# A change to a kernel

A Trainium2 kernel in Tile. Each change is traced through the code before it is run; then its result is given, and at the end why.

## The inputs

From the reference program:

~~~python
D_MODEL = 1024
BATCH = 1
SEQ = 2048
DEPTH = 1
GRID_W = 64
CTX_LEN = 256
N_MIXERS = 3
MIX_SHORTCONV = 0
MIX_HYENA = 1
MIX_ATTN = 2
CONV_W = 3
EPS = 1e-6
HY_ORDER = 2
HY_EMB = 33
HY_BANDS = (HY_EMB - 1) // 2
HY_FILTER_HIDDEN = 64
HY_FAST_DECAY = 0.3
HY_SLOW_DECAY = 1.5
HY_TARGET = 1e-2
HEAD_DIM = 128
N_Q_HEADS = D_MODEL // HEAD_DIM
N_KV_HEADS = 2
Q_PER_KV = N_Q_HEADS // N_KV_HEADS
AXIS_DIM = HEAD_DIM // 2
ROPE_THETA = 10000.0
Q_BLOCK = 128
N_EXPERTS = 16
EC_CAPACITY_FACTOR = 2
D_EXPERT = D_MODEL
kernel_name = "hybrid_conv_hyena_gqa_ec_moe_dit"
_drawn_inputs = setup_inputs
def setup_inputs(seed: int = 0) -> dict:
    key = jax.random.key(seed)
    ks = iter(jax.random.split(key, 40))
    D, F = D_MODEL, D_EXPERT
    nA, nB, nC = (len(_layers_of(k)) for k in range(N_MIXERS))
    QKV = (N_Q_HEADS + 2 * N_KV_HEADS) * HEAD_DIM
    def nrm(shape, s):
        return jax.random.normal(next(ks), shape, jnp.float32) * s
    return {
        "x": nrm((BATCH, SEQ, D), 1.0),
        "c": nrm((BATCH, D), 1.0),
        "ctx": nrm((BATCH, CTX_LEN, D), 1.0),
        "c_ctx": nrm((D,), 1.0),
        "ada_w": nrm((DEPTH, D, 6 * D), 0.5 * D ** -0.5),
        "ada_b": nrm((DEPTH, 6 * D), 0.01),
        "norm_g": 1.0 + nrm((DEPTH, 2, D), 0.02),
        "sc_w_in": nrm((nA, D, 3 * D), D ** -0.5),
        "sc_conv": nrm((nA, CONV_W, D), CONV_W ** -0.5),
        "sc_w_out": nrm((nA, D, D), D ** -0.5),
        "hy_w_in": nrm((nB, D, (HY_ORDER + 1) * D), D ** -0.5),
        "hy_conv": nrm((nB, CONV_W, (HY_ORDER + 1) * D), CONV_W ** -0.5),
        "hy_f_w1": nrm((nB, HY_EMB, HY_FILTER_HIDDEN), HY_EMB ** -0.5),
        "hy_f_b1": nrm((nB, HY_FILTER_HIDDEN), 0.02),
        "hy_f_w2": nrm((nB, HY_FILTER_HIDDEN, HY_FILTER_HIDDEN), HY_FILTER_HIDDEN ** -0.5),
        "hy_f_b2": nrm((nB, HY_FILTER_HIDDEN), 0.02),
        "hy_f_w3": nrm((nB, HY_FILTER_HIDDEN, 2 * HY_ORDER * D), HY_FILTER_HIDDEN ** -0.5),
        "hy_sin_freq": 1.0 + nrm((nB, HY_FILTER_HIDDEN), 0.02),
        "hy_skip": nrm((nB, HY_ORDER, D), 1.0),
        "hy_w_out": nrm((nB, D, D), D ** -0.5),
        "at_w_qkv": nrm((nC, D, QKV), D ** -0.5),
        "at_q_g": 1.0 + nrm((nC, HEAD_DIM), 0.02),
        "at_k_g": 1.0 + nrm((nC, HEAD_DIM), 0.02),
        "at_w_o": nrm((nC, N_Q_HEADS * HEAD_DIM, D), (N_Q_HEADS * HEAD_DIM) ** -0.5),
        "moe_router": nrm((DEPTH, D, N_EXPERTS), D ** -0.5),
        "moe_w_gate": nrm((DEPTH, N_EXPERTS, D, F), D ** -0.5),
        "moe_w_up": nrm((DEPTH, N_EXPERTS, D, F), D ** -0.5),
        "moe_w_down": nrm((DEPTH, N_EXPERTS, F, D), F ** -0.5),
    }
def setup_inputs(seed=0):
    import zlib
    import numpy as np
    out = dict(_drawn_inputs(seed))
    spreads = {}
    factors = {'ada_b': 3.664, 'norm_g': 4.03}
    for name, (base, spread) in spreads.items():
        noise = np.random.default_rng([zlib.crc32(name.encode()), seed]).standard_normal(out[name].shape)
        drawn = base * np.exp(spread * noise) if base else spread * noise
        out[name] = jnp.asarray(drawn.astype(out[name].dtype))
    for name, factor in factors.items():
        out[name] = (out[name] * factor).astype(out[name].dtype)
    return out
~~~

## The kernel

This version passes the check below. Parts that the changes do not touch are left out, as marked.

~~~python
from contextlib import ExitStack
import concourse.bass as bass
import concourse.tile as tile
from concourse import mybir
from concourse._compat import with_exitstack
F32 = mybir.dt.float32
F32R = mybir.dt.float32r
BF = mybir.dt.bfloat16
I32 = mybir.dt.int32
U16 = mybir.dt.uint16
AF = mybir.ActivationFunctionType
ALU = mybir.AluOpType
AX = mybir.AxisListType
PSUM = bass.MemoryType.PSUM
P = 128
D = 1024
L = 2048
E = 16
CAP = 256
KD = D // P
NB = L // P
NQ = 4
QT = L // NQ
EPS = 1e-6
LOW = 14
N_HI = 8
N_LO = 7
NF = 2
FEW = 21
LOW_FEW = 13
# ... lines 31 to 36 stand in the diff
def block_kernel(ctx: ExitStack, tc, x, c, ada_w, ada_b, norm_g, w_in, conv, w_out, router, wg, wu, wd, out):
    nc = tc.nc
    ctx.enter_context(tc.manual_schedule())
    consts = ctx.enter_context(tc.tile_pool(name="consts", bufs=1))
    wpool = ctx.enter_context(tc.tile_pool(name="weights", bufs=1))
    mm = ctx.enter_context(tc.tile_pool(name="mm", bufs=6, space=PSUM))
    tp = ctx.enter_context(tc.tile_pool(name="tp", bufs=2, space=PSUM))
    small = ctx.enter_context(tc.tile_pool(name="small", bufs=2))
    n_raw, n_split = 3, 8
# ... lines 46 to 51 stand in the diff
    nc.vector.tensor_scalar(identf, jp, 0.0, None, op0=ALU.is_equal)
    ones_f = consts.tile([P, P], F32, name="ones_f")
    nc.vector.memset(ones_f, 1.0)
    spacer = consts.tile([1, 1], F32, name="spacer")
    mhalf = consts.tile([P, 1], F32, name="mhalf")
    nc.gpsimd.memset(mhalf, -0.5)
    def row_cols(name, parts, eng=nc.sync):
        t = consts.tile([P, P], F32, name=name)
        nc.gpsimd.memset(t, 0.0)
        r = 0
        for src, offset, n in parts:
            eng.dma_start(t[r:r + n], dram(src, offset, [[P, n], [1, P]]))
            r += n
        return t, r
    def to_cols(name, t, r):
        pt = tp.tile([P, P], F32, name="prow", tag="tp")
        nc.tensor.transpose(pt, t, identf)
        cols = consts.tile([P, r], F32, name=name)
        nc.vector.tensor_copy(cols, pt[:, 0:r])
# ... lines 71 to 73 left out
    nc.scalar.activation(s_col, c_col, AF.Exp, scale=-1.0)
    nc.vector.tensor_scalar(s_col, s_col, 1.0, None, op0=ALU.add)
    nc.vector.reciprocal(s_col, s_col)
    nc.vector.tensor_mul(s_col, s_col, c_col)
    A1 = consts.tile([P, 8], F32, name="A1")
    sh1 = consts.tile([P, 8], F32, name="sh1")
    g2b = consts.tile([P, D], F32, name="g2b")
# ... lines 81 to 89 left out
    def constants(scratch):
        before = consts.tile([P, P], BF, name="before")
        nc.vector.tensor_scalar(before, jp, 0.0, None, op0=ALU.is_gt)
# ... lines 93 to 108 left out
        same, _ = group_of("same", 3, E - 1, [[1, E], [0, 8]])
        sameq, _ = group_of("sameq", 3, NF - 1, [[0, P // (8 * NF)], [1, NF], [0, 8]])
        rep, repf = group_of("rep", 5, 3, [[1, 4]])
        block, _ = group_of("block", 5, 3, [[1, 4], [0, 32]])
        tri = consts.tile([P, P], BF, name="tri")
        nc.vector.tensor_mul(tri, block.bitcast(F32), before)
        mult = consts.tile([P, 5], F32, name="mult")
        nc.gpsimd.iota(mult, pattern=[[4, 5]], base=1, channel_multiplier=0, allow_small_or_imprecise_dtypes=True)
        nc.vector.tensor_scalar(mult, mult, repf, None, op0=ALU.add)
        stepq = consts.tile([P, N_FEW[0] + N_FEW[1], 3], F32, name="stepq")
        biasq = consts.tile([P, N_FEW[0] + N_FEW[1], 2], F32, name="biasq")
        for i in range(N_FEW[0] + N_FEW[1]):
            lo = i >= N_FEW[0]
            unit = 1.0 if lo else float(1 << LOW_FEW)
            st = unit * float(FEW) ** (N_FEW[0] + lo * N_FEW[1] - 1 - i)
# ... lines 124 to 132 left out
        bias = consts.tile([P, N_HI + N_LO, 2], F32, name="bias")
        for i in range(N_HI + N_LO):
            st = (1 << LOW) * 4.0 ** (N_HI - 1 - i) if i < N_HI else 4.0 ** (N_HI + N_LO - 1 - i)
# ... lines 136 to 152 left out
    pieces, n_load, n_high, n_done = [], 6, 6, 6
    ws_of = {}
    def add_piece(src, offset, ap, shape):
        pieces.append((src, offset, ap, shape))
        return len(pieces) - 1
    raws, more = {}, []
    def depth():
        return n_raw + (2 if more else 0)
    load_by = [nc.sync]
    def load_piece(i):
        src, offset, ap, shape = pieces[i]
# ... lines 164 to 169 left out
        load_by[0].dma_start(t, dram(src, offset, ap))
        raws[i] = t
    load_end = [6]
    def load_to(i):
        nonlocal n_load
        while n_load <= min(i, len(pieces) - 1, load_end[0] - 1):
            load_piece(n_load)
            n_load += 1
    def split_high(i):
        nonlocal n_high
        while n_high <= min(i, len(pieces) - 1):
            load_to(n_high)
            t = wpool.tile([P, 2] + pieces[n_high][3], F32R, name="ws", tag="ws", bufs=n_split)
            nc.scalar.activation(t[:, 0], raws[n_high], AF.Copy)
            ws_of[n_high] = t
            n_high += 1
    def split_low(i, eng=None, part=0, n=1):
        nonlocal n_done
        split_high(i)
        t, raw = ws_of[i], raws[i]
        w = pieces[i][3][-1] // n
        s = slice(part * w, (part + 1) * w)
        (eng or nc.vector).tensor_sub(t[:, 1, ..., s], raw[..., s], t[:, 0, ..., s].bitcast(F32))
        if part == n - 1:
            raws.pop(i)
            n_done += 1
            load_to(i + depth())
    def split_to(i, eng=None):
        while n_done <= min(i, len(pieces) - 1):
# ... lines 199 to 208 stand in the diff
        for kk in range(KD // 2):
            for mm_ in (m if isinstance(m, tuple) else (m,)):
                w_moe[mm_, e, h, kk] = add_piece((wg, wu, wd)[mm_], (e * D + 2 * kk * P) * D + h * QT,
                                                 [[D, P], [P * D, 2], [1, QT]], [2, QT])
    for e in range(E + 1):
        for h in range(2):
            if e < E:
                add_moe((0, 1), e, h)
            if e:
                add_moe(2, e - 1, h)
    def rstd_of(src, junk, eng=None):
        ss = small.tile([P, 2], F32, name="ss", tag="ss", bufs=4)
        if eng:
            eng.scalar_tensor_tensor(junk, src, 1.0, src, op0=ALU.mult, op1=ALU.mult, accum_out=ss[:, 0:1])
        else:
            nc.scalar.activation(junk, src, AF.Square, accum_out=ss[:, 0:1])
        nc.gpsimd.tensor_scalar(ss[:, 1:2], ss[:, 0:1], 1.0 / D, EPS, op0=ALU.mult, op1=ALU.add)
        r = small.tile([P, 1], F32, name="rstd", tag="rstd", bufs=6)
        nc.gpsimd.tensor_tensor(r, ss[:, 1:2], mhalf, op=ALU.pow)
        return r
    def keys_of(tile_, pS, low):
        n = pS.shape[1]
# ... lines 231 to 237 left out
    def small_tile(name, bufs=2, n=1, dt=F32):
# ... lines 239 to 245 left out
    def search_few(scratch, keys, work):
# ... lines 247 to 249 left out
        for part in range(2):
# ... lines 251 to 256 left out
            for i in range(N_FEW[part]):
                it, last = first_it + i, i == N_FEW[part] - 1
                st = unit * float(FEW) ** (N_FEW[part] - 1 - i)
                cnt = small_tile("cntq", 2, 5)
                for j in (3, 4, 0, 1, 2):
                    hit = scratch(j, n)
                    if j < 3:
                        nc.vector.scalar_tensor_tensor(hit, key, neg, stepq[:, it, j:j + 1].to_broadcast([P, n]),
                                                       op0=ALU.add, op1=ALU.is_ge, accum_out=cnt[:, j:j + 1])
                    else:
                        with nc.allow_low_precision(reason="integers up to 256"):
                            nc.scalar.activation(hit, key, AF.Sign, bias=nb[:, j - 3:j - 2],
# ... lines 269 to 275 left out
                if not last:
                    nbase = small_tile("nbase", n=2)
                    nc.vector.tensor_scalar(nbase, biasq[:, it + 1], neg, None, op0=ALU.add)
# ... lines 279 to 281 left out
                if not last:
                    nb = small_tile("nb", n=2)
                    nc.vector.scalar_tensor_tensor(nb, hd[:, 20:21].to_broadcast([P, 2]), -st, nbase, op0=ALU.mult,
                                                   op1=ALU.add)
                nn = small_tile("neg", 4)
                nc.vector.tensor_scalar(nn, hd[:, 20:21], -st, neg, op0=ALU.mult, op1=ALU.add)
                neg = nn
            found.append(neg)
        return bits_of(*found)
    def spread(thr, pick_):
        pT = tp.tile([P, P], F32, name="pT", tag="tp")
        nc.tensor.transpose(pT, thr.to_broadcast([P, P]), identf)
# ... lines 294 to 320 stand in the diff
                nc.vector.tensor_scalar(t, t, r, None, op0=ALU.mult)
        pt_hl = {}
        def turn_x(q, k):
            pt = pt_hl[q, k] = tp.tile([P, QT], F32, name="pt", tag="tp")
            for b in range(4):
                nc.tensor.transpose(pt[:, b * P:(b + 1) * P], xq[q][b][:, k * P:(k + 1) * P], identf)
        def scale_x(q, k):
            pt, full = pt_hl.pop((q, k)), m2("full")
            t = hl[q, k] = hl_tile([P, 2, QT])
            nc.scalar.activation(t[:, 0], pt, AF.Identity, scale=A1[:, k:k + 1], bias=sh1[:, k:k + 1])
            nc.scalar.activation(full, pt, AF.Identity, scale=A1[:, k:k + 1], bias=sh1[:, k:k + 1])
            return full
        def low_x(q, k, full):
            nc.vector.tensor_sub(hl[q, k][:, 1], full, hl[q, k][:, 0].bitcast(F32))
        def to_hl(q, k):
            turn_x(q, k)
            low_x(q, k, scale_x(q, k))
        ada_t, ada_a = {}, {}
        groups = [(0, 2), (2, 2), (4, 2), (6, 2)]
        def load_ada_cols(g):
            k0, n = groups[g]
            ada_t[g] = []
            for r in range(0, KD, 2):
                t = hl_tile([P, 2, 2, n * P], F32)
                ada_t[g].append(t)
                for j in range(2):
                    nc.sync.dma_start(t[:, j], dram(ada_w, (r + j) * P * 6 * D + k0 * P,
                                                    [[6 * D, P], [D, 2], [1, n * P]]))
# ... lines 349 to 382 left out
        def in_mm(ps, q, W, k):
            t = hl[q, k]
            for m in range(3):
                wh, wl = W(k, m)
                nc.tensor.matmul(ps[m], wh, t[:, 0], start=(k == 0), stop=False)
                nc.tensor.matmul(ps[m], wl, t[:, 0], start=False, stop=False)
            for m in range(3):
                nc.tensor.matmul(ps[m], W(k, m)[0], t[:, 1], start=False, stop=(k == KD - 1))
        def in_out(ps, q, ct):
            pb, pc, pv = ps
            last = q == NQ - 1
            n = QT + 1 if last else QT
            cs = m2("cs")
            nc.scalar.activation(cs, pc, AF.Copy)
            u = m2("u", QT + 3)
            nc.gpsimd.tensor_copy(u[:, 0:2], carry[:, ct, 0:2])
            nc.vector.tensor_mul(u[:, 2:2 + QT], cs, pv)
            if last:
                nc.gpsimd.memset(u[:, QT + 2:QT + 3], 0.0)
            y = m2("y", QT + 1)
            nc.scalar.activation(y[:, 0:n], u[:, 1:1 + n], AF.Copy, scale=cw[1][:, ct:ct + 1])
            nc.vector.scalar_tensor_tensor(y[:, 0:n], u[:, 0:n], cw[0][:, ct:ct + 1], y[:, 0:n],
                                           op0=ALU.mult, op1=ALU.add)
            nc.vector.scalar_tensor_tensor(y[:, 0:n], u[:, 2:2 + n], cw[2][:, ct:ct + 1], y[:, 0:n],
                                           op0=ALU.mult, op1=ALU.add)
            nc.vector.tensor_mul(y[:, 1:n], y[:, 1:n], pb[:, 0:n - 1])
            t0 = q * QT
            if q:
                nc.gpsimd.tensor_mul(y[:, 0:1], y[:, 0:1], carry[:, ct, 2:3])
                nc.gpsimd.dma_start(vscr[:, ct, t0 - 1:t0 - 1 + n], y[:, 0:n])
            else:
                nc.gpsimd.dma_start(vscr[:, ct, 0:n - 1], y[:, 1:n])
            if not last:
                nc.gpsimd.tensor_copy(carry[:, ct, 0:2], u[:, QT:QT + 2])
# ... lines 417 to 428 stand in the diff
            else:
                nc.vector.scalar_tensor_tensor(ada_acc[g], t, s_col[:, k:k + 1], ada_acc[g], op0=ALU.mult, op1=ALU.add)
            if k == 0:
                bcast_load(dst, ada_b, g * D)
        def ada_end(g, dst):
            for h in range(2):
                pt = tp.tile([P, QT], F32, name="pt", tag="tp")
                nc.tensor.matmul(pt, ones_f, ada_acc[g][:, h * QT:(h + 1) * QT], start=True, stop=True)
                nc.vector.tensor_add(dst[:, h * QT:(h + 1) * QT], pt, dst[:, h * QT:(h + 1) * QT])
            if g == 4:
# ... lines 439 to 444 stand in the diff
        def W_chan(ps_, ct):
            if ps_ == 0 and ct < 2:
                return lambda k, m: tuple(w_pair[m, k // 4][:, j, k % 4, ct * P:(ct + 1) * P] for j in range(2))
            return lambda k, m: tuple(ws_of[w_chan[ps_, ct, m]][:, j, k] for j in range(2))
        def load_w(g):
            for m in range(3):
# ... lines 451 to 457 stand in the diff
            return w_pair[m, g // 2], w_raw[m, g // 2], slice(2 * (g % 2), 2 * (g % 2) + 2)
        def high_w(g, ms=range(3)):
            for m in ms:
                if g % 2 == 0:
                    w_pair[m, g // 2] = wpool.tile([P, 2, 4, 2 * P], F32R, name="ws", tag="ws", bufs=n_split)
                t, raw, s = part_w(g, m)
                nc.scalar.activation(t[:, 0, s], raw[:, s], AF.Copy)
# ... lines 465 to 467 left out
        def wake(n):
            t = mm.tile([P, QT], F32, name="pm", tag="mm")
            for i in range(n):
                nc.tensor.transpose(t[:, 0:P], xq[0][0][:, 0:P], identf)
        def mm_pair(i, k):
            in_mm(pair[i], 0, W_chan(0, i), k)
        load_x(0)
        load_ada_cols(0)
        load_w(0)
# ... lines 477 to 485 stand in the diff
        vcols = to_cols("v_col", vrow, nr)
        bsh_col, bsc_col, g0_col = vcols[:, 0:8], vcols[:, 8:16], vcols[:, 16:24]
        cw = [vcols[:, 24 + 8 * i:32 + 8 * i] for i in range(3)]
        A0 = consts.tile([P, 8], F32, name="A0")
        nc.vector.scalar_tensor_tensor(A0, bsc_col, 1.0, g0_col, op0=ALU.add, op1=ALU.mult)
        for r in range(3):
            ada_mm(0, ada_row(0, r), s_col[:, r:r + 1])
        turn_x(0, 0)
# ... lines 494 to 500 left out
        pair = [new_banks() for _ in range(2)]
        for g in range(4):
# ... lines 503 to 505 left out
            full = scale_x(0, k)
# ... lines 507 to 512 left out
            low_x(0, k, full)
            mm_pair(0, k)
            turn_x(0, k + 1)
            full = scale_x(0, k + 1)
            if more_g:
                ada_cols(g + 1, 1, 5)
            low_x(0, k + 1, full)
            mm_pair(1, k)
            if more_g:
                turn_x(0, k + 2)
# ... lines 523 to 529 stand in the diff
            if g < 2:
                load_ada_cols(g + 2)
                load_w(g + 2)
            if g == 1:
                load_x(1)
            if more_g:
                ada_sum(g + 1)
                low_w(g + 1, 0)
            else:
                in_out(pair[0], 0, 0)
                to_hl(1, 0)
            mm_pair(1, k + 1)
        to_hl(1, 1)
        to_hl(1, 2)
# ... lines 544 to 610 stand in the diff
            vl = hl_tile([P, KD, P])
# ... lines 612 to 617 stand in the diff
            w = ws_of[w_o[k]]
            for h in hs:
                if k == 0:
                    ps[h] = mm.tile([P, QT], F32, name="pm", tag="mm")
                nc.tensor.matmul(ps[h], vh[:, k], w[:, 0, half(h)], start=(k == 0), stop=False)
                nc.tensor.matmul(ps[h], vh[:, k], w[:, 1, half(h)], start=False, stop=False)
            for h in hs:
                nc.tensor.matmul(ps[h], vl[:, k], w[:, 0, half(h)], start=False, stop=(k == KD - 1))
        def out_res(tb, h, soon=None):
            if h == 0:
                u_of[tb] = b4("u")
                ss_of[tb] = small.tile([P, 4], F32, name="ss", tag="ss", bufs=4)
            xt, u, ss, s = xt_of[tb], u_of[tb], ss_of[tb], half(h)
            if soon:
                gA, xA = soon
                nc.vector.tensor_mul(u[:, s], ps_of[tb][h], gA)
                nc.vector.tensor_add(u[:, s], u[:, s], xA)
                router_t_high(tb, h)
                nc.vector.tensor_mul(gA, ps_of[tb][h], g1b[:, s])
                nc.vector.tensor_add(xt[:, s], gA, xt[:, s])
                nc.scalar.activation(junk[:, s], xt[:, s], AF.Square, accum_out=ss[:, h:h + 1])
                return
            nc.vector.tensor_mul(u[:, s], ps_of[tb][h], g1b[:, s])
            nc.vector.tensor_add(xt[:, s], u[:, s], xt[:, s])
            nc.scalar.activation(junk[:, s], xt[:, s], AF.Square, accum_out=ss[:, h:h + 1])
            nc.vector.tensor_mul(u[:, s], xt[:, s], A2b[:, s])
        def out_rms(tb):
            ss = ss_of.pop(tb)
# ... lines 646 to 654 left out
        def halves_out(tb, u, hs=slice(0, 2)):
# ... lines 656 to 665 left out
        def router_join(tb):
            tr = tr_of.pop(tb).rearrange("p (h k) t -> p h (k t)", h=2)
            full = hl_tile([P, KD, P], F32)
# ... lines 669 to 671 left out
            hi, lo = hT_[tb] = hl_tile([P, KD, P]), hl_tile([P, KD, P])
            nc.scalar.activation(hi, full, AF.Copy)
            return full
        def router_low(tb, full):
            hi, lo = hT_[tb]
            nc.vector.tensor_sub(lo, full, hi.bitcast(F32))
        u_last = []
        def out_h2(tb):
            xt, u = xt_of.pop(tb), u_of.pop(tb)
# ... lines 681 to 685 left out
        def router_t_high(tb, g):
# ... lines 687 to 689 left out
            pt = pt_of[tb, g] = tp.tile([P, 4, P], F32, name="pt", tag="tp")
# ... lines 691 to 699 left out
        def router_mm(tb, k0=0, k1=KD):
            if k0 == 0:
                pl_of[tb] = tp.tile([2 * E, P], F32, name="plt", tag="tp")
            pt = pl_of[tb]
# ... lines 704 to 737 left out
        def router_sum(tb):
            pl = tp.tile([P, E], F32, name="pl", tag="tp")
            nc.tensor.matmul(pl, pl_of[tb], fold[0:2 * E, 0], start=True, stop=True)
            pl_of[tb] = pl
        def router_sm(tb):
            pl = pl_of.pop(tb)
            sm = small.tile([P, 3], F32, name="sm", tag="sm", bufs=4)
            lg = small.tile([P, E], F32, name="lg", tag="lg", bufs=2)
            r = r_of.pop(tb)[1]
# ... lines 747 to 752 left out
            nc.scalar.activation(ex, lg, AF.Exp, bias=sm[:, 0:1], scale=-1.0, accum_out=sm[:, 1:2])
            nc.vector.reciprocal(sm[:, 2:3], sm[:, 1:2])
            a = affh[:, tb // 8, :, tb % 8]
            nc.vector.tensor_scalar(affq[:, :, tb // 8, :, tb % 8], ex[:, None, 0:NF].to_broadcast([P, 4, NF]),
                                    sm[:, 2:3], None, op0=ALU.mult)
            nc.vector.tensor_scalar(a, ex, sm[:, 2:3], None, op0=ALU.mult)
            ex_of[tb] = ex
        def router_gate(tb):
            a, ex = affh[:, tb // 8, :, tb % 8], ex_of.pop(tb)
            nc.gpsimd.tensor_copy(aux[:, :, tb, 2], a)
# ... lines 763 to 773 stand in the diff
            for g in range(2):
                pt = tp.tile([P, 4, P], F32, name="pt", tag="tp")
                for j in range(4):
                    nc.tensor.transpose(pt[:, j], sh2b[:, (4 * g + j) * P:(4 * g + j + 1) * P], identf)
                nc.scalar.activation(st[:, half(g)], pt.rearrange("p j t -> p (j t)"), AF.Copy)
            pl = tp.tile([P, E], F32, name="pl", tag="tp")
            for k in range(KD):
                nc.tensor.matmul(pl, st[:, k * P:(k + 1) * P], rt[:, k], start=(k == 0), stop=(k == KD - 1))
# ... lines 782 to 816 left out
        for tb in range(NB - 1):
# ... lines 818 to 828 left out
        tb = NB - 1
# ... lines 830 to 853 left out
        xt, u, r = xt_of[tb], u_of[tb], r_of_last[0]
        pS = tp.tile([P, P], F32, name="pS", tag="tp")
        nc.tensor.transpose(pS, affq.rearrange("p j h e c -> p (j h e c)"), identf)
        first = w_moe[0, 0, 0, 0]
# ... lines 858 to 871 left out
    route = ctx.enter_context(tc.tile_pool(name="route", bufs=1, reuse_waits="tile"))
    def search(key, base, unit, n):
        neg, nb = zero1, bias[:, base]
        for i in range(n):
            st = unit * 4.0 ** (n - 1 - i)
# ... lines 877 to 903 left out
    def slots(e0, n, T, name):
# ... lines 905 to 908 left out
        def blk(t):
# ... lines 910 to 913 left out
        rows = min(4, n) * 2 * NB
# ... lines 915 to 920 left out
        nc.vector.tensor_tensor(blk(slot), af, Tb, op=ALU.is_lt)
        yield
        prefix = tp.tile([P, n, 2, NB], F32, name="prefix", tag="tp")
        for g, t in enumerate(cols):
            o = prefix[:, 4 * g:4 * g + min(4, n)].rearrange("p e m b -> p (e m b)")
            nc.tensor.matmul(o, before, t, start=(g == 0), stop=False, skip_group_check=True)
            nc.tensor.matmul(o, count[:, g:g + 1].to_broadcast([rows, P]), tri[0:rows, 0:rows], start=False, stop=True,
                             skip_group_check=True)
# ... lines 929 to 941 left out
    for _ in slots(0, NF, T, "q"):
# ... lines 943 to 955 left out
    moe = ctx.enter_context(tc.tile_pool(name="moe", bufs=1, reuse_waits="tile"))
    out_rows = out.rearrange("b t d -> (b t) d")
    H = QT
# ... lines 959 to 992 left out
    def fetch(e, i, bank=None):
# ... lines 994 to 997 left out
        pt = (bank or tp).tile([P, 4, P], F32, name="pt", tag="mm" if bank else "tp")
# ... lines 999 to 1009 left out
    def join(e, s):
        tr = tr_of.pop((e, s)).rearrange("p (h k) t -> p h (k t)", h=2)
        full = moe.tile([P, KD * P], F32, name="full", tag="oh" if s else "xs", bufs=1 if s else 2)
# ... lines 1013 to 1016 left out
        hi, lo = (xT_of[e][:, i, :, s * P:(s + 1) * P] for i in range(2))
        nc.scalar.activation(hi, f, AF.Copy)
        nc.vector.tensor_sub(lo, f, hi.bitcast(F32))
    def gate_up(e, fh, between=lambda k: None):
# ... lines 1021 to 1023 left out
        ps = [[mm.tile([P, 2, CAP], F32, name="pm", tag="mm") for _ in range(2)] for _ in range(2)]
        for kk in range(KD // 2):
            for j in range(2):
# ... lines 1027 to 1032 left out
                for f in range(4):
                    c0 = slice(f * P, (f + 1) * P)
                    for m in range(2):
                        o = ps[m][f // 2][:, f % 2]
                        w = ws_of[w_moe[m, e, fh, kk]]
                        nc.tensor.matmul(o, w[:, 0, j, c0], xT[:, 0, k], start=(k == 0 and f % 2 == 0), stop=False,
                                         skip_group_check=True)
                        nc.tensor.matmul(o, w[:, 0, j, c0], xT[:, 1, k], start=False, stop=False,
                                         skip_group_check=True)
                        nc.tensor.matmul(o, w[:, 1, j, c0], xT[:, 0, k], start=False, stop=(k == KD - 1),
                                         skip_group_check=True)
# ... lines 1044 to 1060 left out
    def scatter_part(s, c0, n):
# ... lines 1062 to 1064 left out
        st = nc.gpsimd.indirect_dma_start(
# ... lines 1066 to 1081 left out
            o = mm.tile([P, CAP], F32, name="pm", tag="mm")
# ... lines 1083 to 1089 left out
    def down(e, dh, between=lambda kk: None):
        ps = [mm.tile([P, H], F32, name="pm", tag="mm") for _ in range(2)]
        def product(s, k):
            w, j, t = ws_of[w_moe[2, e, dh, k // 2]], k % 2, slice(s * P, (s + 1) * P)
            h, l = (hT_of[e][k // 4][:, i, k % 4, t] for i in range(2))
            nc.tensor.matmul(ps[s], h, w[:, 0, j], start=(k == 0), stop=False)
            nc.tensor.matmul(ps[s], h, w[:, 1, j], start=False, stop=False)
            nc.tensor.matmul(ps[s], l, w[:, 0, j], start=False, stop=(k == KD - 1))
# ... lines 1098 to 1119 left out
        if dh == 1:
            for s in range(2):
                if s:
                    nc.gpsimd.memset(spacer, 0.0)
                st = nc.gpsimd.indirect_dma_start(
# ... lines 1125 to 1178 left out
def kernel(**inputs):
# ... lines 1180 to 1184 left out
    for name in _INS:
        a = np.ascontiguousarray(inputs[name])
        arrays[f"in_{name}_dram"] = a
        args.append(nc.dram_tensor(f"in_{name}_dram", a.shape, mybir.dt.from_np(a.dtype), kind="ExternalInput").ap())
    args.append(nc.dram_tensor("out_0_dram", (1, L, D), F32, kind="ExternalOutput").ap())
# ... lines 1190 to 1193 left out
~~~

## The check

Each version is built for the chip and then run in the instruction-level simulator with its race detector on. The run must end, and the outputs must be finite and agree with the reference within bounds. A version can fail by a data race, a semaphore race, a deadlock, NaN or inf, wrong values, a read of memory that it has not written, or a refusal by the build. The simulator fills memory that was never written with NaN and refuses most reads of bytes that still belong to an earlier tile. Tile gives a tile its slot at its first write; tiles of one tag take their slots in the order in which the code first writes them, while other ready work may be reordered; a deadlock over slots is found when the kernel is built.

## Change 1, to the kernel above

~~~diff
--- before.py
+++ after.py
@@ -31,6 +31,8 @@
 N_FEW = (4, 3)
 N_DMA = NB - 3
 N_FOUR = N_DMA // 4 * 4
+N_GROUP = 7
+AHEAD = 4
 def dram(src, offset, ap):
     return bass.AP(tensor=src.tensor, offset=src.offset + offset, ap=ap)
 @with_exitstack
@@ -46,6 +48,8 @@
     vscr = tc.dram_tile([P, KD, L], F32, name="vscr")
     hscr = tc.dram_tile([L, D], F32, name="hscr")
     hhalf = tc.dram_tile([L, 2, D], U16, name="hhalf")
+    fscr = tc.dram_tile([N_GROUP, KD // 2, P, QT], F32, name="fscr")
+    rows = tc.dram_tile([3, D], F32, name="rows")
     jp = consts.tile([P, P], I32, name="jp")
     nc.gpsimd.iota(jp, pattern=[[1, P]], base=0, channel_multiplier=-1)
     identf = consts.tile([P, P], F32, name="identf")
@@ -199,10 +203,12 @@
             split_low(n_done, eng)
     r_of_last = []
     w_chan = {}
-    for ps_ in range(2):
-        for ct in range(KD):
-            for m in range(3):
-                w_chan[ps_, ct, m] = add_piece(w_in, m * D + ct * P, [[3 * D, P], [3 * D * P, KD], [1, P]], [KD, P])
+    units = []
+    for c in range(0, KD, 2):
+        units += [((0, c), (0, c + 1)), ((1, c), (2, c)), ((1, c + 1), (2, c + 1))]
+    for ps_, order in enumerate(([(m, ct) for ct in range(KD) for m in range(3)], [x for u in units for x in u])):
+        for m, ct in order:
+            w_chan[ps_, ct, m] = add_piece(w_in, m * D + ct * P, [[3 * D, P], [3 * D * P, KD], [1, P]], [KD, P])
     w_o = [add_piece(w_out, k * P * D, [[D, P], [1, D]], [D]) for k in range(KD)]
     w_moe = {}
     def add_moe(m, e, h):
@@ -294,27 +300,39 @@
         T = consts.tile([P, len(pick_)], F32, name=f"T{len(pick_)}")
         nc.vector.tensor_copy(T, pT[:, pick_[0]:pick_[-1] + 1:8])
         return T
-    with tc.tile_pool(name="mix", bufs=1) as mix:
+    with tc.tile_pool(name="mix", bufs=1) as mix, ExitStack() as ctx_mixd:
         def b4(name, shape=[P, D]):
-            return mix.tile(shape, F32, name=name, tag="b4", bufs=9)
+            return mix.tile(shape, F32, name=name, tag="b4", bufs=4)
+        def hl_tile(shape, dt=F32R, name="hl"):
+            return mix.tile(shape, dt, name=name, tag="hl", bufs=18)
+        def big_tile(shape, dt=F32R, name="ws"):
+            return wpool.tile(shape, dt, name=name, tag="ws", bufs=n_split)
+        chan = ExitStack()
+        cvp = chan.enter_context(tc.tile_pool(name="chan", bufs=1))
+        def wide(name, shape=[P, 2 * QT + 4], dt=F32):
+            return cvp.tile(shape, dt, name=name, tag="wide", bufs=6)
         def m2(name, n=QT, dt=F32):
-            return mix.tile([P, n], dt, name=name, tag="m2", bufs=5)
-        def hl_tile(shape, dt=F32R):
-            return mix.tile(shape, dt, name="hl", tag="hl", bufs=16)
-        junk = mix.tile([P, D], BF, name="junk")
+            return wide(name, [P, n], dt)
+        def junk_tile():
+            return m2("junk", D, BF)
         carry = mix.tile([P, KD, 3], F32, name="carry")
         mix.tile([P, 24], F32, name="mixpad")
         nc.gpsimd.memset(carry, 0.0)
         hl, xq = {}, {}
         def load_x(q, b0=0, b1=4):
             xq.setdefault(q, [])
+            pair_ = None
             for b in range(b0, b1):
-                t = b4("xt")
+                if q == 1:
+                    pair_ = big_tile([P, 2, D], F32, "xt") if b % 2 == 0 else pair_
+                    t = pair_[:, b % 2]
+                else:
+                    t = b4("xt")
                 nc.sync.dma_start(t, x[0, q * QT + b * P:q * QT + (b + 1) * P, :])
                 xq[q].append(t)
         def norm_x(q, b, eng=None, r=None):
             t = xq[q][b]
-            r = r or rstd_of(t, junk)
+            r = r or rstd_of(t, junk_tile())
             if eng is nc.scalar:
                 nc.scalar.activation(t, t, AF.Copy, scale=r)
             else:
@@ -417,12 +435,16 @@
                 nc.vector.tensor_copy(carry[:, ct, 2:3], pb[:, QT - 1:QT])
         def bcast_load(dst, src, off):
             nc.sync.dma_start(dst, dram(src, off, [[0, P], [1, D]]))
-        ada_acc, ada_in = {}, {}
+        ada_acc, ada_in, ada_dst = {}, {}, {}
         def ada_load(g, k):
             ada_in[g, k] = b4("aw")
             nc.sync.dma_start(ada_in[g, k], ada_w[0, k * P:(k + 1) * P, g * D:(g + 1) * D])
-        def ada_add(g, k, dst):
+        def ada_add(g, k, dst=None):
             t = ada_in.pop((g, k))
+            if dst is None:
+                if k == 0:
+                    ada_dst[g] = b4("dst")
+                dst = ada_dst[g]
             if k == 0:
                 ada_acc[g] = b4("acc")
                 nc.vector.tensor_scalar(ada_acc[g], t, s_col[:, 0:1], None, op0=ALU.mult)
@@ -439,6 +461,8 @@
                 gt = b4("gt")
                 bcast_load(gt, norm_g, D)
                 nc.vector.scalar_tensor_tensor(dst, dst, 1.0, gt, op0=ALU.add, op1=ALU.mult)
+            if g < 5:
+                nc.gpsimd.dma_start(rows[g - 2:g - 1], dst[0:1])
         def new_banks():
             return [mm.tile([P, QT], F32, name="pm", tag="mm") for _ in range(3)]
         w_pair, w_raw = {}, {}
@@ -451,7 +475,7 @@
                 if g == 0:
                     w_raw[m, 0] = wpool.tile([P, 4, 2 * P], F32, name="raw", tag="raw", bufs=n_raw)
                 elif g == 2:
-                    w_raw[m, 1] = hl_tile([P, 4, 2 * P], F32) if m else b4("rb", [P, 4, 2 * P])
+                    w_raw[m, 1] = hl_tile([P, 4, 2 * P], F32)
                 nc.sync.dma_start(w_raw[m, g // 2][:, 2 * (g % 2):2 * (g % 2) + 2],
                                   dram(w_in, 2 * g * P * 3 * D + m * D, [[3 * D, P], [3 * D * P, 2], [1, 2 * P]]))
         def part_w(g, m):
@@ -477,9 +501,9 @@
         load_ada_cols(1)
         load_w(1)
         vrow, nr = row_cols("v_row", [(ada_b, 0, 16), (norm_g, 0, 8), (conv, 0, 24)], nc.gpsimd)
-        rs = [rstd_of(xq[0][b], m2("sq", D, BF) if b % 2 else junk, nc.vector if b % 2 else None) for b in range(3)]
+        rs = [rstd_of(xq[0][b], junk_tile(), nc.vector if b % 2 else None) for b in range(3)]
         norm_x(0, 0, nc.scalar, rs[0])
-        rs.append(rstd_of(xq[0][3], m2("sq", D, BF), nc.vector))
+        rs.append(rstd_of(xq[0][3], junk_tile(), nc.vector))
         norm_x(0, 1, nc.scalar, rs[1])
         for b in range(2, 4):
             norm_x(0, b, None, rs[b])
@@ -523,7 +547,7 @@
                 high_w(g + 1)
                 ada_cols(g + 1, 5, KD)
             else:
-                rs = [rstd_of(xq[1][b], junk) for b in range(4)]
+                rs = [rstd_of(xq[1][b], junk_tile()) for b in range(4)]
                 for b in range(4):
                     norm_x(1, b, None, rs[b])
             mm_pair(0, k + 1)
@@ -544,67 +568,208 @@
         load_end[0] = len(pieces)
         load_to(n_done + n_raw - 1)
         pend = (pair[1], 0, 1)
-        g1b = b4("g1b")
-        A2b = sh2b = None
-        steps = [(ps_, ct, q) for ps_ in range(2) for ct in range(KD) for q in (2 * ps_, 2 * ps_ + 1)
-                 if ps_ or q or ct > 1]
-        todo = [(5, k) for k in range(KD)] + [(2, k) for k in range(KD)]
-        ada_ready, ada_fin = [], []
-        for i, (ps_, ct, q) in enumerate(steps):
+        T4, B11, T1, T2, B21, T3, B22 = range(N_GROUP)
+        group_of_k = {(2, 0): B11, (2, 1): B21, (3, 1): B22}
+        rows_F = {}
+        def full_x(q, k, dst):
+            pt = pt_hl.pop((q, k))
+            nc.scalar.activation(dst, pt, AF.Identity, scale=A1[:, k:k + 1], bias=sh1[:, k:k + 1])
+        def save_full(q, j):
+            t = hl_tile([P, 2, QT], F32, "fx")
+            for h in range(2):
+                turn_x(q, j + 4 * h)
+                full_x(q, j + 4 * h, t[:, h])
+            for h in range(2):
+                nc.gpsimd.dma_start(fscr[group_of_k[q, h], j], t[:, h])
+        def load_other(j):
+            rows_F[j] = hl_tile([P, 2, QT], F32, "fy")
+            for h in range(2):
+                nc.sync.dma_start(rows_F[j][:, h], fscr[(B11, B21)[h], j])
+        def save_sums(j):
+            lo = rows_F.pop(j)
+            hi = hl_tile([P, 2, QT], F32, "fx")
+            for h in range(2):
+                turn_x(3, j + 4 * h)
+                full_x(3, j + 4 * h, hi[:, h])
+            nc.gpsimd.dma_start(fscr[B22, j], hi[:, 1])
+            t = wide("tsum", [P, 2, QT])
+            nc.vector.tensor_sub(t[:, 0], hi[:, 0], lo[:, 0])
+            nc.gpsimd.dma_start(fscr[T1, j], t[:, 0])
+            nc.vector.tensor_sub(t[:, 1], hi[:, 1], t[:, 0])
+            nc.gpsimd.dma_start(fscr[T2, j], t[:, 1])
+            nc.vector.tensor_sub(hi[:, 0], hi[:, 1], hi[:, 0])
+            nc.gpsimd.dma_start(fscr[T3, j], hi[:, 0])
+            nc.vector.tensor_sub(lo[:, 1], lo[:, 1], t[:, 1])
+            nc.gpsimd.dma_start(fscr[T4, j], lo[:, 1])
+        grp, full_of = {}, {}
+        def load_full(g, i):
+            full_of[g, i] = b4("fu", [P, 2, QT])
+            nc.sync.dma_start(full_of[g, i], fscr[g, 2 * i:2 * i + 2].rearrange("j p t -> p j t"))
+        def split_full(g, i):
+            f = full_of.pop((g, i))
+            if g <= T2:
+                t = big_tile([P, 2, 2, QT], name="tg")
+                nc.scalar.activation(t[:, :, 0], f, AF.Copy)
+                nc.vector.tensor_sub(t[:, :, 1], f, t[:, :, 0].bitcast(F32))
+                for j in range(2):
+                    grp[g, 2 * i + j] = t[:, j]
+                return
+            for j in range(2):
+                t = grp[g, 2 * i + j] = hl_tile([P, 2, QT], name="tg")
+                nc.scalar.activation(t[:, 0], f[:, j], AF.Copy)
+                nc.vector.tensor_sub(t[:, 1], f[:, j], t[:, 0].bitcast(F32))
+        blk = {}
+        def raw_half(i, h):
+            return raws[i][:, 4 * h:4 * h + 4]
+        def piece_done(i):
+            nonlocal n_high, n_done
+            raws.pop(i)
+            n_high = n_done = i + 1
+            load_to(i + depth())
+        first_s = w_chan[1, 0, 0]
+        def make_block(n):
+            u, i = divmod(n, N_GROUP)
+            a, b = first_s + 2 * u, first_s + 2 * u + 1
+            t = blk[n] = hl_tile([P, 2, KD // 2, P], name="sb")
+            p, h = ((b, 1), (a, 0), (b, 1), (b, 1), (a, 1), (a, 0), (b, 0))[i]
+            full = raw_half(p, h)
+            if i == 2:
+                nc.vector.tensor_add(full, raw_half(b, 0), full)
+            elif i == 3:
+                nc.vector.tensor_sub(full, full, raw_half(a, 0))
+            elif i == 5:
+                nc.vector.tensor_sub(full, full, raw_half(b, 0))
+                nc.vector.tensor_sub(raw_half(b, 0), raw_half(a, 1), raw_half(b, 1))
+            nc.scalar.activation(t[:, 0], full, AF.Copy)
+            nc.vector.tensor_sub(t[:, 1], full, t[:, 0].bitcast(F32))
+            if i > 4:
+                piece_done(p)
+        def product(o, n, first):
+            t, g = blk.pop(n), n % N_GROUP
+            for j in range(KD // 2):
+                r = grp[g, j]
+                last = j == KD // 2 - 1
+                nc.tensor.matmul(o, t[:, 0, j], r[:, 0], start=(first and j == 0), stop=False, skip_group_check=True)
+                nc.tensor.matmul(o, t[:, 1, j], r[:, 0], start=False, stop=False, skip_group_check=True)
+                nc.tensor.matmul(o, t[:, 0, j], r[:, 1], start=False, stop=last, skip_group_check=True)
+        gates, later = {}, {}
+        def at(n, f):
+            later.setdefault(n, []).append(f)
+        def conv_start(ct, c, v):
+            o = v[:, 2:2 + 2 * QT]
+            nc.vector.tensor_mul(o, c[:, 2:2 + 2 * QT], o)
+            nc.gpsimd.tensor_copy(v[:, 0:2], carry[:, ct, 0:2])
+            nc.gpsimd.memset(v[:, 2 * QT + 2:2 * QT + 3], 0.0)
+            n = 2 * QT + 1
+            nc.scalar.activation(c[:, 0:n], v[:, 1:1 + n], AF.Copy, scale=cw[1][:, ct:ct + 1])
+        def conv_rest(ct, c, v):
+            n = 2 * QT + 1
+            nc.vector.scalar_tensor_tensor(c[:, 0:n], v[:, 0:n], cw[0][:, ct:ct + 1], c[:, 0:n],
+                                           op0=ALU.mult, op1=ALU.add)
+            nc.vector.scalar_tensor_tensor(c[:, 0:n], v[:, 2:2 + n], cw[2][:, ct:ct + 1], c[:, 0:n],
+                                           op0=ALU.mult, op1=ALU.add)
+        def conv_gate(ct, c):
+            n = 2 * QT + 1
+            nc.vector.tensor_mul(c[:, 1:n], c[:, 1:n], gates.pop(ct)[:, 2:2 + n - 1])
+            nc.gpsimd.tensor_mul(c[:, 0:1], c[:, 0:1], carry[:, ct, 2:3])
+            nc.gpsimd.dma_start(vscr[:, ct, L - n:L], c[:, 0:n])
+        def unit_step(u, i, st):
+            n = N_GROUP * u + i
+            if i in (0, 1, 2, 4):
+                st[i] = mm.tile([P, QT], F32, name="pm", tag="mm")
+            o = st[(0, 1, 2, 1, 4, 1, 2)[i]]
+            product(o, n, i in (0, 1, 2, 4))
+            if i == 1:
+                st["x"] = wide("cx")
+            if i == 2:
+                st["y"] = wide("cy")
+            x, y = st.get("x"), st.get("y")
+            q0, q1 = slice(2, 2 + QT), slice(2 + QT, 2 + 2 * QT)
+            if i in (1, 2, 3, 5):
+                dst = {1: (x, q0), 2: (y, q1), 3: (x, q1), 5: (y, q0)}[i]
+                nc.scalar.activation(dst[0][:, dst[1]], o, AF.Copy)
+            elif i == 4:
+                nc.vector.tensor_add(x[:, q0], x[:, q0], o)
+            elif i == 6:
+                nc.vector.tensor_add(y[:, q1], y[:, q1], y[:, q0])
+                nc.vector.tensor_add(y[:, q0], y[:, q0], st[0])
+                nc.vector.tensor_add(x[:, q1], x[:, q1], o)
+                (m, ct), (_, ct2) = units[u]
+                if m == 0:
+                    gates[ct], gates[ct2] = x, y
+                else:
+                    at(n + 1, lambda: conv_start(ct, x, y))
+                    at(n + 2, lambda: conv_rest(ct, x, y))
+                    at(n + 3, lambda: conv_gate(ct, x))
+        end_plain = w_chan[0, KD - 1, 2]
+        steps = [(ct, q) for ct in range(KD) for q in range(2) if q or ct > 1]
+        todo, ready = [(5, k) for k in range(KD)], []
+        x_step = 5
+        for i, (ct, q) in enumerate(steps):
             in_out(*pend)
             if i == 5:
                 for t in cnts:
                     nc.vector.tensor_copy(t, zero1.to_broadcast([P, 4]))
-            if (ps_, ct, q) == (1, 1, 2):
-                A2b, sh2b = b4("A2b"), b4("sh2b")
-                todo = [(4, k) for k in range(KD)] + [(3, k) for k in range(KD)]
-            dst = {2: g1b, 3: sh2b, 4: A2b, 5: g2b}
-            for g in ada_fin:
-                ada_end(g, dst[g])
-            for g, k in ada_ready:
-                ada_add(g, k, dst[g])
-            ada_fin = [g for g, k in ada_ready if k == KD - 1]
-            ada_ready, todo = todo[:2], todo[2:]
-            for g, k in ada_ready:
+            for g, k in ready:
+                ada_add(g, k, g2b)
+                if k == KD - 1:
+                    ada_end(g, g2b)
+            ready, todo = todo[:2], todo[2:]
+            for g, k in ready:
                 ada_load(g, k)
-            nxt = w_chan[ps_, ct, 2]
-            if ps_ == 0 or ct < KD - 1:
-                split_to(nxt + (1 if q % 2 == 0 else 3))
-            else:
-                split_to(nxt + (2 if q % 2 == 0 else 5))
-            if (ps_, ct) == (0, KD - 2):
-                load_x(2 + q)
-            if (ps_, ct, q) == (0, KD - 1, 0):
-                for b in range(4):
-                    norm_x(2, b)
+            nxt = w_chan[0, ct, 2]
+            split_to(min(end_plain, nxt + (1 if q % 2 == 0 else 3)))
+            if i in (x_step, x_step + 3):
+                load_x(2 if i == x_step else 3)
+            last_i = len(steps) - 1
             ps = new_banks()
             for k in range(KD):
-                in_mm(ps, q, W_chan(ps_, ct), k)
-                if (ps_, ct, q) == (0, 0, 1) and k + 3 < KD:
+                in_mm(ps, q, W_chan(0, ct), k)
+                if (ct, q) == (0, 1) and k + 3 < KD:
                     to_hl(1, k + 3)
-                if (ps_, ct, q) == (0, KD - 1, 1):
-                    to_hl(2, k)
-                    if k >= 4:
-                        norm_x(3, k - 4)
-                if (ps_, ct, q) == (1, 0, 2) and k:
-                    to_hl(3, k - 1)
-                    if k == KD - 1:
-                        to_hl(3, k)
+                if i in (x_step, x_step + 3) and k in (2, 3, 4, 5):
+                    norm_x(2 if i == x_step else 3, k - 2)
+                if i == x_step + 1 and k % 2 == 1:
+                    save_full(2, k // 2)
+                if i == x_step + 3 and k == 7:
+                    load_other(0)
+                if i in (x_step + 4, x_step + 5) and k in (1, 5):
+                    j = 2 * (i - x_step - 4) + k // 4
+                    save_sums(j)
+                    if j < 3:
+                        load_other(j + 1)
+                if i == last_i - 1 and k == 7:
+                    for s in range(4):
+                        load_full(s // 2, s % 2)
+                if i == last_i:
+                    if k in (1, 3, 5, 6):
+                        make_block((1, 3, 5, 6).index(k))
+                    if k in (1, 2, 4, 6, 7):
+                        s = (1, 2, 4, 6, 7).index(k)
+                        split_full(s // 2, s % 2)
+                        load_full((s + 4) // 2, s % 2)
             pend = (ps, q, ct)
             if i == 3:
                 before, ones_b, tri, slot_r, step, bias, need, zero1, cnts, aux, same, quick = constants(m2)
                 nc.sync.dma_start(rt, dram(router, 0, [[E, P], [E * P, KD], [1, E]]))
                 nc.scalar.activation(rts[:, :, 0], rt, AF.Copy)
                 nc.vector.tensor_sub(rts[:, :, 1], rt, rts[:, :, 0].bitcast(F32))
-        vb_of, xt_of, vs_of, u_of, ps_of, pl_of, hT_, ex_of, ss_of, r_of, pt_of = ({} for _ in range(11))
-        def half(h):
-            return slice(h * QT, (h + 1) * QT)
+        at(0, lambda: in_out(*pend))
+        for s in range(5, 2 * N_GROUP):
+            n = (0, 0, 1, 1, 2, 2, 3, 4, 4)[s - 5]
+            def refill(g=s // 2, i=s % 2):
+                split_full(g, i)
+                if 2 * g + i + 4 < 2 * N_GROUP:
+                    load_full((2 * g + i + 4) // 2, i)
+            at(n, refill)
+        todo = [(g, k) for g in (2, 3, 4) for k in range(KD)]
+        n_steps = N_GROUP * len(units)
+        ready, fin = [], []
+        st = {}
+        bc = {}
         def out_load(tb):
             vb_of[tb] = hl_tile([P, KD, P], F32)
             nc.sync.dma_start(vb_of[tb], vscr[:, :, tb * P:(tb + 1) * P])
-        def out_load_x(tb):
-            xt_of[tb] = b4("xt")
-            nc.sync.dma_start(xt_of[tb], x[0, tb * P:(tb + 1) * P, :])
         def out_split(tb):
             vb = vb_of.pop(tb)
             vh = hl_tile([P, KD, P])
@@ -612,6 +777,58 @@
             nc.scalar.activation(vh, vb, AF.Copy)
             nc.vector.tensor_sub(vl, vb, vh.bitcast(F32))
             vs_of[tb] = vh, vl
+        vb_of, vs_of = {}, {}
+        for n in range(n_steps):
+            u, i = divmod(n, N_GROUP)
+            if i == 0:
+                st = {}
+            if n + AHEAD < n_steps:
+                make_block(n + AHEAD)
+            for f in later.pop(n, []):
+                f()
+            if n >= 7 and n % 3 == 0:
+                for g in fin:
+                    ada_end(g, ada_dst[g])
+                fin = []
+                for g, k in ready:
+                    ada_add(g, k)
+                    if k == KD - 1:
+                        fin = [g]
+                ready, todo = todo[:1], todo[1:]
+                for g, k in ready:
+                    ada_load(g, k)
+            unit_step(u, i, st)
+            left = n_steps - 1 - n
+            if left < 5:
+                split_to(w_o[(1, 3, 5, 6, 7)[4 - left]])
+            if left == 4:
+                out_load(0)
+            if left == 2:
+                out_split(0)
+            if left == 1:
+                out_load(1)
+                for g, name in ((2, "g1b"), (4, "A2b"), (3, "sh2b")):
+                    bc[g] = b4(name)
+                    nc.sync.dma_start(bc[g], bass.AP(tensor=rows.tensor, offset=rows.offset + (g - 2) * D, ap=[[0, P], [1, D]]))
+        g1b, A2b, sh2b = bc[2], bc[4], bc[3]
+        for n in sorted(later):
+            for f in later[n]:
+                f()
+        chan.close()
+        mixd = ctx_mixd.enter_context(tc.tile_pool(name="mixd", bufs=1, reuse_waits="tile"))
+        def m2(name, n=QT, dt=F32):
+            return mixd.tile([P, n], dt, name=name, tag="m2", bufs=5)
+        def b4(name, shape=[P, D]):
+            if name == "xt":
+                return mixd.tile(shape, F32, name=name, tag="xt", bufs=3)
+            return hl_tile(shape, F32, name)
+        junk = mixd.tile([P, D], BF, name="junk")
+        xt_of, u_of, ps_of, pl_of, hT_, ex_of, ss_of, r_of, pt_of = ({} for _ in range(9))
+        def half(h):
+            return slice(h * QT, (h + 1) * QT)
+        def out_load_x(tb):
+            xt_of[tb] = b4("xt")
+            nc.sync.dma_start(xt_of[tb], x[0, tb * P:(tb + 1) * P, :])
         def out_mm(tb, k, hs=(0, 1)):
             ps = ps_of.setdefault(tb, {})
             vh, vl = vs_of[tb]
@@ -763,11 +980,6 @@
             for j in (3, 4):
                 nc.gpsimd.tensor_sub(ex, a if j == 3 else ex, aux[:, :, tb, j - 1])
                 nc.gpsimd.tensor_copy(aux[:, :, tb, j], ex)
-        out_load(0)
-        out_load(1)
-        out_split(0)
-        split_to(w_o[-1])
-        in_out(*pend)
         lshift = consts.tile([P, E], F32, name="lshift")
         def shift_logits():
             st = b4("st")
~~~

### Trace

1. The diff, hunk by hunk.
 - Constants `N_GROUP = 7`, `AHEAD = 4`.
 - DRAM tiles `fscr` [7,4,P,QT] and `rows` [3,D].
 - Pieces of the second pass go in `units` order; the loop variable is `c`.
 - Pools: `b4` 9 to 4 slots, `hl` 16 to 18, `m2` becomes `wide` (6 slots), `load_x(1)` moves to tag `ws`.
 - `ada_add` may allocate its own `dst`; `ada_end` writes `rows` for g < 5.
 - One `w_raw` moves to `hl`; `junk` becomes `junk_tile()`.
 - Main loop: q 0 and 1 plain, q 2 and 3 by seven products over groups in `ws`/`hl`, with PSUM tag `mm`.
 - `g1b`, `A2b`, `sh2b` are reloaded from `rows`; `mixd` replaces `chan`.
 - The old prologue of the output phase is removed.

2. `for c in range(0, KD, 2)` rebinds the kernel's argument `c`. Is the tensor needed later? `s_col` is computed from `c_col` well above, so its load was traced earlier. `conv_start` has its own `c`. The comprehension's `x` is local to the comprehension. No printed line reads the tensor `c` afterwards.

3. Product algebra. Let A be pieces a, b by k-halves and B be k-halves by q2, q3. `save_sums` gives T1 = B12-B11, T2 = B22-T1, T3 = B22-B12, and `lo[:, 1] - t[:, 1]` = B21-T2.
 Blocks in order are A22, A11, A21+A22 (in place), that minus A11, A12, A11-A21, and A12-S2 written into `raw_half(b, 0)`.
 Bank 1 gathers P1, then P1+P6, then +P7, copied to x q0, x q1 and y q0. Bank 2 holds P5 (copied to y q1), then P5+P3. At i = 6, y q1 = P5+U3, y q0 = U3+st[0], x q1 = U2+P5+P3; at i = 4, x q0 = P1+P2. These are the four Winograd outputs, signs included.

4. PSUM. Products 3, 5 and 6 continue with `start=False` after a `stop`. The Trainium skill's PSUM page says the last flag has no effect on the bits, so they add. Each tile has its own bank. A unit takes four of the six `mm` slots, and the next unit's first two fill the rest. `in_out(*pend)` is traced at n = 0 before the unit's first product. No cycle appears.

5. `ws` slots, 8. Groups 0 to 3 take two each. In step 13, `split_full` s = 0..4 takes five beside ct 7's three, which is exactly 8. s = 5 comes at n = 0, after ct 7's matmuls.
 At the end, `split_to(w_o[1])` at left = 4 (n = 79, i = 2) needs two; T4's pair was last read at n = 77, and B11's at n = 78. w_o[7] takes the eighth slot after T2's use at n = 80. This fits.

6. `hl` slots, 18. Groups 4 to 6 take 12 and the blocks at most 5, making 17. During step 13 the q = 0 tiles are already dead, so four blocks fit. Refills: group g is needed at n = g, and s = 4,5 are ready by n = 0, 6,7 by n = 1, 8,9 by n = 2, 10,11 by n = 3 and 12,13 at n = 4. All come in time.

7. `wide`: two gates, two tiles of the unit in convolution and two new ones make six. `conv_gate` pops the older gate before the following unit's `cy` needs another turn. Convolution offsets: n = 1025, the store goes to `L - n` = 1023, and q = 1 stored up to 1022. That joins without a gap or overlap.

8. Space of the mix region: before 9*4096 + 5*2080 + 2048 + 16*4096 = 114848 bytes; after 4*4096 + 6*4128 + 18*4096 = 114880. Growth is 32 bytes and the total cannot be formed. `mixd` needs at most 3*4096 + 5*2060 + 2048 = 24636 against `chan`'s 24768.

9. Who writes `rows` before the three broadcasts? The only writer is `nc.gpsimd.dma_start(rows[g - 2:g - 1], dst[0:1])` in `ada_end`, for g = 2, 3, 4 giving rows 0, 1, 2. The work list is `todo = [(g, k) for g in (2, 3, 4) for k in range(KD)]`, 24 entries, one per visit.
 Visits happen under `if n >= 7 and n % 3 == 0`. n = 7 and 8 are not multiples of 3, so the first visit is n = 9. It only loads entry 0.

10. Entry j is loaded at n = 9 + 3j and added at n = 12 + 3j; an end comes one visit after the last add.
 - g = 2: entry 7 is added at n = 33, ended at n = 36.
 - g = 3: entry 15 is added at 57, ended at 60.
 - g = 4: entry 23, (4, 7), is loaded at 78 and added at 81, giving `fin = [4]`; the end would come at n = 84.
 `n_steps = N_GROUP * len(units)` = 7 * 12 = 84, so the last n is 83, and 82 and 83 are not multiples of 3.

11. Does something finish g = 4 after the loop? What follows is `g1b, A2b, sh2b = bc[2], bc[4], bc[3]`, then the `later` functions (`conv_*` only), then `chan.close()`. No printed line calls `ada_end(4, ...)`. A visit at n = 6 would have put the last end on n = 81, just before the load; the schedule is one visit short.

12. The consumer: at left = 1 (n = 82) the loop loads `bc[4]` from `rows.offset + (g - 2) * D` = row 2, with a partition step of 0. Rows 0 and 1 have been stored, and row 2 was never written. The simulator's fill there is NaN.
 `A2b` then feeds `nc.vector.tensor_mul(u[:, s], xt[:, s], A2b[:, s])` for the router and MoE input, so nothing hides it. No slot waits on the missing end: `dst[4]` and `acc[4]` have no further readers and are freed, so `b4` holds three broadcasts without deadlock.

13. Remaining places. `b4` in the unit loop: dst, acc, the added `aw` and the next `aw` make four; the end of g frees dst and acc before the next g's first add. `load_x(3)` at step 8 follows the last `turn_x(2, ...)` at step 6. `fscr` writes and reads are ordered as tile accesses; the `rows` reads go through a hand-built AP on the same tensor, and how the builder follows that is not printed, but row 2 fails regardless.

14. Weighing: the missing `ada_end(4)` is certain on every schedule and comes from plain counting. Slots, algebra and group readiness hold as far as the printed lines show. The forecast is a failure by reading row 2 of `rows`, memory never written; the same event could be reported as NaN, which is the second choice.

Verdict before the run: it reads memory that it has not written, or goes out of bounds (chance of passing: 4 in 100).

### Result

The version produced NaN or inf.

~~~text
NonfiniteError: rows_78 has 131072 nan elements, 100%
~~~

## Trying a fix

Steps 10 to 12 found it: `rows_78` is `rows`, and 131072 is P * D = 128 * 1024, one whole broadcast. The 100% NaN fits row 2, whose `ada_end` never runs. The repair must supply that visit; starting at n = 6 puts the last end at n = 81.

~~~diff
--- before.py
+++ after.py
@@ -787,5 +787,5 @@
             for f in later.pop(n, []):
                 f()
-            if n >= 7 and n % 3 == 0:
+            if n >= 6 and n % 3 == 0:
                 for g in fin:
                     ada_end(g, ada_dst[g])
~~~

Entry 23 is now loaded at n = 75, added at 78 and ended at 81, so row 2 is stored before the loads at 82. The last `fu` tile is split at n = 4, leaving `b4` free at 6; `gt` adds a third tile beside `dst` and `acc`. Space is unchanged. The risks are an untracked order between the row 2 store and its hand-built read, one step apart, and faults in the output phase that the NaN hid. Chance of passing: 77 in 100.

The patched version passed the check.

The run confirms that visits from n = 6 store row 2 before its broadcast, and that the hand-built read of `rows` one step later draws no complaint; the patched version was not run on a chip. The patch cures the fault and gives up nothing of the change. The margin is one step: the last end at 81, the broadcasts at 82. No fault that the NaN might have hidden in the output phase showed.

## Why change 1 failed

A row of a DRAM tile such as `rows` holds a value only after a store to it has run; that the simulator fills memory that was never written with NaN is the check's stated rule. Before the change, the 16 entries of groups 4 and 3 had 14 steps at two entries each and needed 10, and the result stayed in SBUF. A chip (not run) would be harmed: by the code, `A2b` would hold whatever that DRAM had.

The trace in hindsight. The forecast of a failure and its cause were right; the kind reported, NaN, was its second choice. Steps 10 to 12 decided it and hold when recounted. So does step 11's remark that a visit at n = 6 would end on 81: the patched version does just that and passed. Step 8's "5*2060" for `mixd` rests on left-out uses of `m2`, so that figure is a guess. Step 13 left open how the hand-built AP on `rows` is followed; the patched version keeps that AP and passed.

To carry over. When work is spread over loop visits by a modulus with load, add and finish in successive visits, compute the visit of the last finish and compare it with the loop's end and with the first reader of its result.
